# A change to a kernel

A Trainium2 kernel in Tile for eight cores. Each change is traced through the code before it is run; then its result is given, and at the end why.

## The inputs

From the reference program:

~~~python
D_MODEL = 1024
BATCH = 1
SEQ = 512
DEPTH = 2
N_MIXERS = 2
N_A_LAYERS = (DEPTH + 1) // 2
N_B_LAYERS = DEPTH // 2
RMS_EPS = 1e-6
NEG_INF = -1e30
A_GROUPS = ((128, 1), (512, 4), (2048, 16))
A_N_GROUPS = len(A_GROUPS)
A_HEADS = 16
A_HEAD_DIM = D_MODEL // A_HEADS
A_WIDTH = A_HEADS * A_HEAD_DIM
A_IN_WIDTH = A_N_GROUPS * 3 * A_WIDTH
ROPE_THETA = 10000.0
B_HEADS = 4
B_KEY_DIM = D_MODEL // 2 // B_HEADS
B_VAL_DIM = D_MODEL // B_HEADS
B_QK_WIDTH = B_HEADS * B_KEY_DIM
B_V_WIDTH = B_HEADS * B_VAL_DIM
B_GATE_RANK = 16
B_GATE_TAU = 16.0
B_CHUNK = 64
B_IN_WIDTH = 2 * B_QK_WIDTH + 2 * B_V_WIDTH + 2 * B_GATE_RANK
FFN_HIDDEN = -(-8 * D_MODEL // (3 * 256)) * 256
kernel_name = "hybrid_dilated_attn_gla_encoder"
_drawn_inputs = setup_float32
def setup_float32(seed: int = 0) -> dict:
    key = jax.random.key(0)
    ks = jax.random.split(key, 16)
    def nrm(k, shape, scale):
        return jax.random.normal(k, shape, jnp.float32) * scale
    return {
        "x": nrm(ks[0], (BATCH, SEQ, D_MODEL), 1.0),
        "attn_norm": 1.0 + nrm(ks[1], (DEPTH, D_MODEL), 0.02),
        "ffn_norm": 1.0 + nrm(ks[2], (DEPTH, D_MODEL), 0.02),
        "a_w_in": nrm(ks[3], (N_A_LAYERS, D_MODEL, A_IN_WIDTH), D_MODEL ** -0.5),
        "a_q_norm": 1.0 + nrm(ks[4], (N_A_LAYERS, A_N_GROUPS, A_HEAD_DIM), 0.02),
        "a_k_norm": 1.0 + nrm(ks[5], (N_A_LAYERS, A_N_GROUPS, A_HEAD_DIM), 0.02),
        "a_w_out": nrm(ks[6], (N_A_LAYERS, A_WIDTH, D_MODEL), A_WIDTH ** -0.5),
        "b_w_in": nrm(ks[7], (N_B_LAYERS, D_MODEL, B_IN_WIDTH), D_MODEL ** -0.5),
        "b_w_gate_f": nrm(ks[8], (N_B_LAYERS, B_GATE_RANK, B_QK_WIDTH), B_GATE_RANK ** -0.5),
        "b_gate_bias_f": nrm(ks[9], (N_B_LAYERS, B_QK_WIDTH), 0.1),
        "b_w_gate_b": nrm(ks[10], (N_B_LAYERS, B_GATE_RANK, B_QK_WIDTH), B_GATE_RANK ** -0.5),
        "b_gate_bias_b": nrm(ks[11], (N_B_LAYERS, B_QK_WIDTH), 0.1),
        "b_out_norm": 1.0 + nrm(ks[12], (N_B_LAYERS, B_HEADS, B_VAL_DIM), 0.02),
        "b_w_out": nrm(ks[13], (N_B_LAYERS, B_V_WIDTH, D_MODEL), B_V_WIDTH ** -0.5),
        "ffn_w_gate_up": nrm(ks[14], (DEPTH, D_MODEL, 2 * FFN_HIDDEN), D_MODEL ** -0.5),
        "ffn_w_down": nrm(ks[15], (DEPTH, FFN_HIDDEN, D_MODEL), FFN_HIDDEN ** -0.5),
    }
def setup_float32(seed=0):
    import zlib
    import numpy as np
    out = dict(_drawn_inputs(seed))
    spreads = {}
    factors = {'a_q_norm': 8.0,
     'a_k_norm': 8.0,
     'b_gate_bias_f': 3.728,
     'b_gate_bias_b': 3.617,
     'b_out_norm': 5.823}
    for name, (base, spread) in spreads.items():
        noise = np.random.default_rng([zlib.crc32(name.encode()), seed]).standard_normal(out[name].shape)
        drawn = base * np.exp(spread * noise) if base else spread * noise
        out[name] = __import__('jax').numpy.asarray(drawn.astype(out[name].dtype))
    for name, factor in factors.items():
        out[name] = (out[name] * factor).astype(out[name].dtype)
    return out
def setup_inputs():
    return {k: jnp.asarray(v).astype(jnp.bfloat16) for k, v in setup_float32(0).items()}
~~~

## The kernel

This version passes the check below. Parts that the changes do not touch are left out, as marked.

~~~python
import math
from contextlib import ExitStack
import ml_dtypes
import numpy as np
from concourse import bass, mybir
BF = mybir.dt.bfloat16
F16 = mybir.dt.float16
F32 = mybir.dt.float32
I32 = mybir.dt.int32
U16 = mybir.dt.uint16
AF = mybir.ActivationFunctionType
OP = mybir.AluOpType
AX = mybir.AxisListType
GROUPS = [list(range(8))]
ALL = ("core_a", "core_b", "hbm")
EPS = 1e-6
H = 352
def input_shard_spec():
    return {
        "ffn_norm": (None, ALL),
        "a_w_out": (None, None, ALL),
        "b_w_gate_f": (None, None, ("core_a", "core_b")),
        "b_gate_bias_f": (None, ("core_a", "core_b")),
        "b_w_gate_b": (None, None, ("core_a", "core_b")),
        "b_gate_bias_b": (None, ("core_a", "core_b")),
        "b_out_norm": (None, ("core_a", "core_b"), "hbm"),
        "b_w_out": (None, None, ALL),
        "ffn_w_down": (None, None, ALL),
    }
def _constants():
# ... lines 31 to 35 left out
    c["cos"] = np.tile(np.cos(ang), (4, 1))
    c["sin"] = np.tile(np.sin(ang), (4, 1))
# ... lines 38 to 50 left out
    tok = 4 * (q % 32) + q // 32
# ... lines 52 to 72 left out
    sel = np.tile((s <= t).astype(np.uint16), (1, 2))
# ... lines 74 to 79 left out
def kernel(tc, ins, outs):
    nc = tc.nc
    out = outs[0]
    V, A, PE, SP = nc.vector, nc.scalar, nc.tensor, nc.sync
    mm = PE.matmul
# ... lines 85 to 90 left out
    with tc.sbuf_pool(name="w", bufs=1) as W, tc.sbuf_pool(name="tmp", bufs=3) as T, tc.psum_pool(name="ps", bufs=8) as P:
        pool_a = ExitStack()
        WA = pool_a.enter_context(tc.sbuf_pool(name="wa", bufs=1))
        def wt(shape, dt, name, tag=None):
            return W.tile(shape, dt, name=name, **({} if tag is None else {"tag": tag}))
        def ps(name, dt=F32):
            return P.tile([128, 512 if dt == F32 else 1024], dt, name=name, tag="ps")
        def tmp(shape, dt, name, bufs=None):
            if bufs is None:
                size = shape[1] * (4 if dt == F32 else 2)
                tag, bufs = {2048: ("t2048", 5), 1024: ("t1024", 14), 512: ("t512", 6)}.get(size, (name, 3))
                return T.tile(shape, dt, name=name, tag=tag, bufs=bufs)
            return T.tile(shape, dt, name=name, bufs=bufs)
        x = ins["x"][0]
        xt = [WA.tile([128, 1024], BF, name=f"xt{a}") for a in range(4)]
# ... lines 106 to 108 left out
        k5 = WA.tile([128, 1280], F16, name="k5")
# ... lines 110 to 112 left out
        A.dma_start(out=grow[0:8, :], in_=attn_norm[0].rearrange("(k p) -> k p", p=128))
        A.dma_start(out=k5[:, 0:128], in_=d5[:, 0:128])
# ... lines 115 to 121 left out
        K = {}
# ... lines 123 to 134 left out
        for n_, i in enumerate(order):
            wA[i] = WA.tile([128, 8, 128], BF, name=f"wA{i}")
# ... lines 137 to 139 left out
        k2 = WA.tile([128, 4, 512], BF, name="k2")
        SP.dma_start(out=k2[:], in_=d2[:, :].rearrange("p (a b) -> p a b", a=4))
        xo = WA.tile([128, 4, 128], BF, name="xo")
# ... lines 143 to 150 left out
        def ffn_tiles(l, pool):
            wo[l] = pool.tile([128, 8, 128], BF, name=f"wo{l}")
            wgu[l] = pool.tile([128, 8, 2, H], BF, name=f"wgu{l}")
            wd[l] = pool.tile([128, 3, 8, 128], BF, name=f"wd{l}")
        ffn_tiles(0, W)
        def load_ffn(l):
            SP.dma_start(out=wo[l][:], in_=ins["a_w_out" if l == 0 else "b_w_out"][0].rearrange("(k p) c -> p k c", p=128))
            gu = ins["ffn_w_gate_up"][l].rearrange("(k p) c -> p k c", p=128)
            for i in range(2):
                SP.dma_start(out=wgu[l][:, :, i, :], in_=gu[:, :, bass.ds(pid * H + i * 2816, H)])
            dn = ins["ffn_w_down"][l].rearrange("(r h) c -> h r c", r=8)
            for m in range(3):
                n = 128 if m < 2 else 96
                SP.dma_start(out=wd[l][0:n, m], in_=dn[128 * m:128 * m + n])
        load_ffn(0)
        bw = ins["b_w_in"][0].rearrange("(k p) c -> p k c", p=128)
        wq = wt([128, 8, 128], BF, "wq")
        wkv = wt([128, 8, 3, 128], BF, "wkv")
        wr = wt([128, 8, 128], BF, "wr")
        wz = wt([128, 8, 32], BF, "wz")
        other = pid + 1 - 2 * (pid % 2)
        SP.dma_start(out=wz[:], in_=bw[:, :, 3072:3104])
# ... lines 173 to 176 left out
        SP.dma_start(out=wkv[:, :, 2, :], in_=bw[:, :, bass.ds(other * 128 + 1024, 128)])
        wgb = wt([33, 256], BF, "wgb")
        nc.gpsimd.memset(wgb[:], 0.0)
        SP.dma_start(out=wgb[0:16, 0:128], in_=ins["b_w_gate_f"][0])
        SP.dma_start(out=wgb[16:32, 128:256], in_=ins["b_w_gate_b"][0])
        SP.dma_start(out=wgb[32:33, 0:128], in_=ins["b_gate_bias_f"][:, :])
        SP.dma_start(out=wgb[32:33, 128:256], in_=ins["b_gate_bias_b"][:, :])
        k3 = wt([128, 256], U16, "k3")
        SP.dma_start(out=k3[:], in_=d3[:, :])
        epst = wt([128, 2], F32, "epst")
        nc.gpsimd.memset(epst[:, 0:1], EPS)
        nc.gpsimd.memset(epst[:, 1:2], -0.5 * math.log(128.0))
        v0 = WA.tile([128, 5, 128], F16, name="v0")
# ... lines 190 to 193 left out
        def evac(o_, i_):
            ev_i[0] += 1
            if ev_i[0] % 2:
                A.activation(o_, i_, AF.Copy)
            else:
                V.tensor_copy(o_, i_)
        cur = {}
        def open_collective(dsts):
            cur["stack"] = ExitStack()
            cur["cc"] = cur["stack"].enter_context(tc.collective(replica_groups=GROUPS, shared_outs=dsts, sems=len(dsts)))
            cur["n"] = 0
        def gather(dst, src, pat):
            cc = cur["cc"]
            sem = cc.sems[cur["n"]]
            cur["n"] += 1
            inc = cc.remote_dma_broadcast_einops(dst, src, remote_sem=sem, **pat)
            cc.wait_inc(sem, inc, acquire=[dst])
        AG = dict(repeat="R p f -> S p R f")
        A2A = dict(rearrange="R p S f -> S p R f")
        ORDERED = tc.manual_schedule(engines={mybir.EngineType.PE, mybir.EngineType.DVE, mybir.EngineType.Activation})
        stack = ExitStack()
        stack.enter_context(ORDERED)
        A.preload_act_table_set("natural_log_exp_and_others")
        wu = tmp([128, 512], BF, "wu")
        V.memset(wu[:], 0.0)
        wup = ps("wup")
        for i in range(13):
            mm(wup[:], wu[:, 0:128], wu[:], start=True, stop=True)
        gcol = wt([128, 14], F32, "gcol")
        gcol2 = wt([128, 4], F32, "gcol2")
        hn = WA.tile([128, 8, 512], F16, name="hn")
        st = tmp([128, 12], F32, "st")
        junk = [tmp([128, 1024], BF, "junk") for _ in range(2)]
        xn = [tmp([128, 1024], F16, "xn") for _ in range(4)]
        def rstd(a):
            A.activation(st[:, 4 + a:6 + a], st[:, a:a + 2], AF.Ln, scale=1.0 / 1024, bias=epst[:, 0:1])
            A.activation(st[:, 8 + a:10 + a], st[:, 4 + a:6 + a], AF.Exp, scale=-0.5)
        V.tensor_tensor_reduce(junk[0][:], xt[0][:], xt[0][:], 1.0, 0.0, OP.mult, OP.add, st[:, 0:1])
        A.activation(junk[1][:], xt[1][:], AF.Square, accum_out=st[:, 1:2])
        rstd(0)
        A.activation(junk[1][:], xt[3][:], AF.Square, accum_out=st[:, 3:4])
        V.tensor_tensor_reduce(junk[0][:], xt[2][:], xt[2][:], 1.0, 0.0, OP.mult, OP.add, st[:, 2:3])
        rstd(2)
        gps = ps("gps", BF)
        PE.transpose(gps[:, 0:14], grow[0:14, :], ident[0:14, 0:14])
        tps = [ps("tp", F16) for _ in range(4)]
        def x_tr(a):
            V.tensor_scalar(xn[a][:], xt[a][:], st[:, 8 + a:9 + a], None, op0=OP.mult)
        x_tr(0)
        x_tr(1)
        V.tensor_copy(gcol[:], gps[:, 0:14])
        V.tensor_scalar(gcol[:, 8:11], gcol[:, 8:11], 0.125, None, op0=OP.mult)
        x_tr(2)
        x_tr(3)
# ... lines 248 to 252 left out
        for k in range(8):
            src = tps[k // 2][:, 512 * (k % 2):512 * (k % 2) + 512]
            if k % 2 == 0:
                A.activation(hn[:, k, :], src, AF.Copy, scale=gcol[:, k:k + 1])
            else:
                V.tensor_scalar(hn[:, k, :], src, gcol[:, k:k + 1], None, op0=OP.mult)
        qk = {}
        qps, u12 = {}, {}
        kpad = WA.tile([128, 640], F16, name="kpad")
        nc.gpsimd.memset(kpad[:, 0:64], 0.0)
        nc.gpsimd.memset(kpad[:, 576:640], 0.0)
        def qk_mm(i):
            qps[i] = qp = ps("qp")
            for k in range(8):
                mm(qp[:], wA[i][:, k, :], hn[:, k, :], start=(k == 0), stop=(k == 7))
        def qk_tab(i):
            g, w = divmod(i, 3)
            gi = 8 + 3 * w + g
            cg = tmp([128, 512], F16, "cg")
            sg = tmp([128, 512], F16, "sg")
            V.tensor_scalar(cg[:], K5["cos"], gcol[:, gi:gi + 1], None, op0=OP.mult)
            V.tensor_scalar(sg[:], K5["sin"], gcol[:, gi:gi + 1], None, op0=OP.mult)
            u12[i] = (cg, sg)
        def qk_a(i):
            sq = tmp([128, 512], BF, "sq")
            A.activation(sq[:], qps[i][:], AF.Square)
            u1 = tmp([128, 512], F16, "u1")
            u2 = tmp([128, 512], F16, "u2")
            cg, sg = u12[i]
            V.tensor_tensor(u1[:], qps[i][:], cg[:], op=OP.mult)
            V.tensor_tensor(u2[:], qps[i][:], sg[:], op=OP.mult)
            u12[i] = (sq, u1, u2)
        def qk_b(i):
            sq, u1, u2 = u12[i]
            msp = ps("msp")
            mm(msp[:], K["bd"], sq[:], start=True, stop=True)
            rp = ps("rp")
            mm(rp[:], ident16, u1[:], start=True, stop=False)
            mm(rp[:], K5["rot"], u2[:], start=False, stop=True)
            u12[i] = (msp, rp)
        def qk_c(i):
# ... lines 294 to 302 left out
            qf = WA.tile([128, 512], F16, name=f"qf{i}")
# ... lines 304 to 316 left out
        v12 = WA.tile([128, 4, 256], F16, name="v12")
        hnp = hn[:].rearrange("q k (j p) -> q k p j", p=4)
        def v12_tile(p):
            vp = ps("vp")
            for i in range(2):
                for k in range(8):
                    mm(vp[:, 128 * i:128 * i + 128], hnp[:, k, p, :], wA[5 + 3 * i][:, k, :], start=(k == 0), stop=(k == 7))
            return lambda: evac(v12[:, p, :], vp[:, 0:256])
        def v0_tile(u):
            lo, hi = max(0, 128 * u - 64), min(512, 128 * u + 64)
            po = 64 if u == 0 else 0
            vp = ps("vp")
            n = hi - lo
            for k in range(8):
                mm(vp[po:po + n, 0:128], hn[:, k, lo:hi], wA[2][:, k, :], start=(k == 0), stop=(k == 7))
            return lambda: evac(v0[po:po + n, u, :], vp[po:po + n, 0:128])
        ev = v12_tile(0)
# ... lines 334 to 340 left out
        U = [dict(c=u // 4, pp=u // 2 % 2, h=u % 2) for u in range(8)]
        def at_score(u):
            c, pp, h = u["c"], u["pp"], u["h"]
            hs = slice(64 * h, 64 * h + 64)
            u["sc"] = sc = ps("sc")
            for i in range(4):
                p, b = 2 * pp + i // 2, 2 * c + i % 2
                mm(sc[32 * i:32 * i + 32, 0:256], qs[0, 0][hs, p, 32 * b:32 * b + 32], kpad[hs, 128 * b:128 * b + 256],
                   start=True, stop=True, skip_group_check=True)
            for g in (1, 2):
                for i in range(2):
                    mm(sc[64 * i:64 * i + 64, 128 + 128 * g:256 + 128 * g], qs[g, 0][hs, 2 * pp + i, 64 * c:64 * c + 64],
                       qs[g, 1][hs, 2 * pp + i, :], start=True, stop=True, skip_group_check=True)
        def at_max(u):
            u["nm"] = nm = tmp([128, 4], F32, "nm")
            u["ng"] = ng = tmp([128, 512], F32, "ng")
            V.tensor_tensor_reduce(ng[:], u["sc"][:], k2[:, 2 * u["c"] + u["pp"], :], -1.0, 3e38, OP.add, OP.min, nm[:, 0:1])
        def at_exp(u):
            nm = u["nm"]
            u["pe"] = pe = tmp([128, 512], F16, "pe")
            A.activation(pe[:], u["ng"][:], AF.Exp, scale=-1.0, bias=nm[:, 0:1], accum_out=nm[:, 1:2])
        def at_diag(u):
            nm = u["nm"]
            V.reciprocal(nm[:, 2:3], nm[:, 1:2])
            u["dg"] = dg = tmp([128, 128], F16, "dg")
            V.tensor_scalar(dg[:], ident16, nm[:, 2:3], None, op0=OP.mult)
        def at_pt(u):
            u["pt"] = pt = ps("pt")
            for i in range(4):
                mm(pt[:, 128 * i:128 * i + 128], u["pe"][:, 128 * i:128 * i + 128], u["dg"][:], start=True, stop=True)
            u["pts"] = pts = tmp([128, 512], F16, "pts")
            A.activation(pts[:], pt[:], AF.Copy)
        pos = {}
        def at_pv(u):
# ... lines 375 to 379 left out
            for i in range(2):
# ... lines 381 to 383 left out
                for b in range(2):
                    o = 64 * i + 32 * b
                    for w in range(2):
                        mm(po[hs, o:o + 32], v0[:, 2 * c + b + w, 64 * h:64 * h + 64], pts[:, 128 * w + o:128 * w + o + 32],
                           start=False, stop=(b == 1 and w == 1), skip_group_check=True)
            if h == 1:
                o = oca[2 * c + pp]
                V.tensor_copy(o[:], po[:, 0:128])
                gather(CA[c].eo[pp], o[:], AG)
        class Block:
            def __init__(self, dst, hf, gain, name):
                self.dst, self.hf, self.gain, self.name = dst, hf, gain, name
            def a(self):
                self.pay = wt([128, 130], BF, f"pay_{self.name}", f"pay_{self.name[1:]}")
                self.sq = tmp([128, 128], BF, "hsq")
                V.tensor_tensor(self.sq[:], self.hf, self.hf, op=OP.mult)
                A.activation(self.pay[:, 0:128], self.hf, AF.Copy, scale=self.gain)
            def b(self):
                sp = ps("sp")
                mm(sp[:, 0:1], self.sq[:], K["ones"][:, 0:1], start=True, stop=True)
                V.tensor_scalar(self.pay[:, 128:129], sp[:, 0:1], EPS / 8, None, op0=OP.add)
                V.scalar_tensor_tensor(self.pay[:, 129:130], sp[:, 0:1], EPS / 8, self.pay[:, 128:129], op0=OP.add, op1=OP.subtract)
                gather(self.dst, self.pay[:], AG)
        def scale_a(ev):
            b = ev.shape[1]
            ms = tmp([128, b], F32, "ms")
            V.tensor_reduce(ms[:], ev[:, :, :, 128:130], axis=AX.XY, op=OP.add)
            y = tmp([128, b], F32, "ny0")
            V.tensor_scalar(y[:].bitcast(I32), ms[:].bitcast(I32), -0.5, 1597463007.0, op0=OP.mult, op1=OP.add)
            for c_ in (-3.0, -12.0):
                t, z = tmp([128, b], F32, "nt"), tmp([128, b], F32, "ny")
                for s_ in range(b):
                    V.scalar_tensor_tensor(t[:, s_:s_ + 1], y[:, s_:s_ + 1], ms[:, s_:s_ + 1], y[:, s_:s_ + 1], op0=OP.mult, op1=OP.mult)
                for s_ in range(b):
                    V.scalar_tensor_tensor(z[:, s_:s_ + 1], t[:, s_:s_ + 1], c_, y[:, s_:s_ + 1], op0=OP.add, op1=OP.mult)
                y = z
            dgs = []
            for s_ in range(b):
                dg = tmp([128, 128], F32, "dgf")
                V.tensor_scalar(dg[:], identf, y[:, s_:s_ + 1], 1.0 / 16, op0=OP.mult, op1=OP.mult)
                dgs.append(dg)
            return dgs, y
        def scale_b(dgs):
            rp = ps("rbp")
            for s_, dg in enumerate(dgs):
                mm(rp[:, 128 * s_:128 * s_ + 128], onesf, dg[:], start=True, stop=True)
            return rp
        def hidden(m):
            return 128 if m < 2 else 96
        class Chunk:
            def __init__(self, l, n, slot, res, tiles):
                self.l, self.n, self.slot, self.res = l, n, slot, res
                self.eo, self.ev, self.ha = tiles
                self.hf = self.tile([128, n], F32, "hf")
                self.blocks = [Block(self.ev[:, i], self.hf[:, 128 * i:128 * i + 128], gcol2[:, 1 + l:2 + l], f"{l}{slot}{i}") for i in range(n // 128)]
            def tile(self, shape, dt, name):
                return wt(shape, dt, f"{name}_{self.l}{self.slot}", f"{name}_{self.slot}")
            def out_proj_a(self, i):
                op = ps("op")
                for r in range(8):
                    mm(op[:, 0:128], wo[self.l][:, r, :], self.eo[i][:, r, :], start=(r == 0), stop=(r == 7))
                hs = slice(128 * i, 128 * i + 128)
                V.tensor_tensor(self.hf[:, hs], op[:, 0:128], self.res[:, hs], op=OP.add)
                self.blocks[i].a()
            def out_proj_b(self, i):
                self.blocks[i].b()
            def gate_up(self, m):
                l, n, h = self.l, self.n, hidden(m)
                if m == 0:
                    self.hid = self.tile([128, 3, n], BF, "hid")
                    self.rb = self.tile([128, n], F32, "rb")
                    dgs, self.y = scale_a(self.ev)
                gp = ps("gp")
                up = gp if n == 128 else ps("up")
                o = 128 if n == 128 else 0
                for i, t in enumerate((gp[0:h, 0:n], up[0:h, o:o + n])):
                    for r in range(8):
                        mm(t.rearrange("q (a b) -> q a b", b=128), wgu[l][:, r, i, 128 * m:128 * m + h], self.ev[:, :, r, 0:128],
                           start=(r == 0), stop=(r == 7))
                if m == 0:
                    rp = scale_b(dgs)
                    A.activation(self.rb[:], rp[:, 0:n], AF.Copy)
                gs = tmp([128, n], BF, "gs")
                V.tensor_tensor(gs[0:h, :], gp[0:h, 0:n], self.rb[0:h, :], op=OP.mult)
                sl = tmp([128, n], BF, "sl")
                A.activation(sl[0:h, :], gs[0:h, :], AF.Silu)
                V.tensor_tensor(self.hid[0:h, m, :], up[0:h, o:o + n], sl[0:h, :], op=OP.mult)
                gather(self.ha[0:h, m], self.hid[0:h, m, :], AG)
            def down(self, ms=(0, 1, 2)):
                if ms[0] == 0:
                    self.dp = ps("dp")
                for m in ms:
                    h = hidden(m)
                    for r in range(8):
                        mm(self.dp[:, 0:self.n], wd[self.l][0:h, m, r, :], self.ha[0:h, m, r, :], start=(m == 0 and r == 0),
                           stop=(m == 2 and r == 7), skip_group_check=True)
            def add(self, out_):
                yt = tmp([128, self.n], F32, "yt")
                V.tensor_tensor(yt[:], self.dp[:, 0:self.n], self.rb[:], op=OP.mult)
                for i in range(self.n // 128):
                    hs = slice(128 * i, 128 * i + 128)
                    V.tensor_tensor(out_[:, hs], yt[:, hs], self.hf[:, hs], op=OP.add)
            def down_t(self, ms=(0, 1, 2)):
                b = self.n // 128
                if ms[0] == 0:
                    self.dt = [ps("dt") for _ in range(b)]
                for m in ms:
                    h = hidden(m)
                    for s_ in range(b):
                        for r in range(8):
                            mm(self.dt[s_][:, 0:128], self.ha[0:h, m, r, 128 * s_:128 * s_ + 128], wd[self.l][0:h, m, r, :],
                               start=(m == 0 and r == 0), stop=(m == 2 and r == 7), skip_group_check=True)
            def residual_t(self):
                b = self.n // 128
                t = ps("hft")
                for s_ in range(b):
                    PE.transpose(t[:, 128 * s_:128 * s_ + 128], self.hf[:, 128 * s_:128 * s_ + 128], identf)
                self.hft = self.tile([128, self.n], F32, "hft")
                A.activation(self.hft[:], t[:, 0:self.n], AF.Copy)
                self.yr = self.tile([128, b], F32, "yr")
                V.tensor_scalar(self.yr[:], self.y[:], 1.0 / 16, None, op0=OP.mult)
            def finish(self, ef, tok):
                b = self.n // 128
                pf = self.tile([128, b, 128], BF, "pf")
                for s_ in range(b):
                    V.scalar_tensor_tensor(pf[:, s_, :], self.dt[s_][:, 0:128], self.yr[:, s_:s_ + 1], self.hft[:, 128 * s_:128 * s_ + 128],
                                           op0=OP.mult, op1=OP.add)
                gather(ef, pf[:], dict(repeat="R p t f -> S p t R f"))
                SP.dma_start(out=out[0, tok:tok + self.n, :].rearrange("(t p) (r f) -> p t r f", p=128, r=8), in_=ef)
        h2 = wt([128, 512], F32, "h2")
        evb = wt([128, 2, 2, 8, 130], BF, "evb")
        oca = [wt([128, 128], BF, f"oca{i}") for i in range(4)]
        dsts, CA = [], []
        for c in range(2):
            eo = wt([128, 2, 8, 128], BF, f"eo0{c}", f"eo{c}")
            ev = wt([128, 2, 8, 130], BF, f"ev0{c}", f"ev{c}")
            ha = wt([128, 3, 8, 256], BF, f"ha0{c}", f"ha{c}")
            C = Chunk(0, 256, c, xres[:, 256 * c:256 * c + 256], ([eo[:, 0], eo[:, 1]], ev, ha))
            C.next = [Block(evb[:, c, i], h2[:, 256 * c + 128 * i:256 * c + 128 * i + 128], gcol2[:, 0:1], f"b{c}{i}") for i in range(2)]
            CA.append(C)
            dsts += [eo[:, 0], eo[:, 1], ev[:, 0], ev[:, 1], ha[:, 0], ha[:, 1], ha[0:96, 2], evb[:, c, 0], evb[:, c, 1]]
        open_collective(dsts)
        out_steps = {7: lambda: CA[0].out_proj_a(0), 8: lambda: CA[0].out_proj_b(0),
                     9: lambda: CA[0].out_proj_a(1), 10: lambda: CA[0].out_proj_b(1)}
        extra = {0: 1, 1: 2, 2: 3}
        for s_ in range(11):
            if s_ < 8:
                at_score(U[s_])
                at_max(U[s_])
            if s_ in extra:
                vev = v12_tile(extra[s_])
            if 1 <= s_ < 9:
                at_diag(U[s_ - 1])
            if 2 <= s_ < 10:
                at_pt(U[s_ - 2])
            if s_ < 8:
# ... lines 540 to 544 left out
            if s_ == 5:
                xps = ps("xps", BF)
                for p in range(4):
                    PE.transpose(xps[:, 128 * p:128 * p + 128], xo[:, p, :], ident)
                A.activation(xres[:].rearrange("q (c p j) -> q p c j", c=2, p=4), xps[:, 0:512].rearrange("q (p c j) -> q p c j", p=4, c=2), AF.Copy)
                gps2 = ps("gps2", BF)
                PE.transpose(gps2[:, 0:4], grow2[0:4, :], ident[0:4, 0:4])
                V.tensor_copy(gcol2[:], gps2[:, 0:4])
            if s_ in out_steps:
                out_steps[s_]()
        A.preload_act_table(AF.Silu)
        def next_a(C):
            c = C.slot
            C.add(h2[:, 256 * c:256 * c + 256])
            for b in C.next:
                b.a()
        def next_b(C):
            for b in C.next:
                b.b()
        pools = ExitStack()
        BW = dict(z=(lambda r: wz[:, r, :], 32), r=(lambda r: wr[:, r, :], 128), q=(lambda r: wq[:, r, :], 128),
                  k=(lambda r: wkv[:, r, 0, :], 128), v=(lambda r: wkv[:, r, 1, :], 128), x=(lambda r: wkv[:, r, 2, :], 128))
        pool_a.close()
        WB = pools.enter_context(tc.sbuf_pool(name="wb", bufs=1, reuse_waits="tile"))
        class Half:
            def __init__(self, c):
                self.c = c
                self.t = {n_: WB.tile([128, 256], BF, name=f"{n_}T{c}") for n_ in "qkvx"}
                self.t["z"] = WB.tile([33, 256], BF, name=f"zT{c}")
                self.t["r"] = WB.tile([128, 256], F32, name=f"rT{c}")
                nc.gpsimd.memset(self.t["z"][32:33, :], 1.0)
                self.la = WB.tile([128, 2, 256], BF, name=f"la{c}")
                self.qt = WB.tile([128, 2, 256], BF, name=f"qt{c}")
                self.kt = WB.tile([128, 2, 256], BF, name=f"kt{c}")
                self.kv = WB.tile([128, 2, 3, 128], BF, name=f"kv{c}")
                self.ke = WB.tile([128, 2, 2, 128], BF, name=f"ke{c}")
                self.dec = WB.tile([128, 2, 2, 2], F32, name=f"dec{c}")
                self.am = WB.tile([128, 256], BF, name=f"am{c}")
                self.sr = WB.tile([128, 256], BF, name=f"sr{c}")
                self.ps = {}
            def start(self):
                self.dgs, _ = scale_a(evb[:, self.c])
            def mm(self, names):
                t = ps("bp")
                for i, n_ in enumerate(names):
                    lhs, n = BW[n_]
                    for r in range(8):
                        mm(t[0:n, 256 * i:256 * i + 256].rearrange("q (a b) -> q a b", b=128), lhs(r), evb[:, self.c, :, r, 0:128],
                           start=(r == 0), stop=(r == 7))
                    self.ps[n_] = t[0:n, 256 * i:256 * i + 256]
            def scale(self):
                rp = scale_b(self.dgs)
                self.rb = tmp([128, 256], F32, "rbB")
                A.activation(self.rb[:], rp[:, 0:256], AF.Copy)
            def ev(self, names):
                for n_ in names:
                    n = 32 if n_ == "z" else 128
                    V.tensor_tensor(self.t[n_][0:n, :].rearrange("q (w p j) -> q p w j", w=2, p=4),
                                    self.ps[n_].rearrange("q (p w j) -> q p w j", p=4, w=2),
                                    self.rb[0:n, :].rearrange("q (p w j) -> q p w j", p=4, w=2), op=OP.mult)
            def gates(self):
                gp = ps("gatep")
                for w in range(2):
                    mm(gp[:, 256 * w:256 * w + 256], self.t["z"][0:33, 128 * w:128 * w + 128], wgb[:], start=True, stop=True)
                ab = tmp([128, 512], F32, "ab")
                A.activation(ab[:], gp[:], AF.Abs)
                mn = tmp([128, 512], F32, "mn")
                V.tensor_scalar(mn[:], gp[:], 0.0, None, op0=OP.min)
                ex = tmp([128, 512], F32, "ex")
                A.activation(ex[:], ab[:], AF.Exp, scale=-1.0)
                l1 = tmp([128, 512], F32, "l1")
                A.activation(l1[:], ex[:], AF.Ln, bias=1.0)
                self.mn, self.l1 = mn, l1
            def gates2(self):
                V.tensor_tensor(self.la[:], self.mn[:].rearrange("q (a b) -> q a b", a=2),
                                self.l1[:].rearrange("q (a b) -> q a b", a=2), op=OP.subtract)
            def tokens(self):
                for w in range(2):
                    t = ps("kvp", BF)
                    for i, n_ in enumerate("kvx"):
                        PE.transpose(t[:, 128 * i:128 * i + 128], self.t[n_][:, 128 * w:128 * w + 128], ident)
                    V.tensor_copy(self.kv[:, w], t[:, 0:384].rearrange("q (a b) -> q a b", a=3))
            def decay(self):
                la = self.la
                bp = ps("bcum")
                for d in range(2):
                    for w in range(2):
                        o = 256 * d + 128 * w
                        mm(bp[:, o:o + 128], la[:, w, 128 * d:128 * d + 128], K["m1" if d == 0 else "m2"], start=True, stop=True)
                sp = ps("suf")
                for d in range(2):
                    for w in range(2):
                        o = 256 * d + 128 * w
                        mm(sp[:, o:o + 128], K["m3" if d == 0 else "m4"], la[:, w, 128 * d:128 * d + 128], start=True, stop=True)
                tot = ps("tot")
                for w in range(2):
                    for d in range(2):
                        o = 4 * w + 2 * d
                        mm(tot[:, o:o + 2], la[:, w, 128 * d:128 * d + 128], K["mt"][:, 2 * d:2 * d + 2], start=True, stop=True)
                self.en = en = tmp([128, 512], BF, "en")
                self.ep = ep = tmp([128, 512], BF, "ep")
                self.es = es = tmp([128, 512], BF, "es")
                A.activation(en[:], bp[:], AF.Exp, scale=-1.0)
                A.activation(ep[:], bp[:], AF.Exp, bias=epst[:, 1:2])
                A.activation(es[:], sp[:], AF.Exp)
                A.activation(self.dec[:], tot[:, 0:8].rearrange("q (a b c) -> q a b c", a=2, b=2), AF.Exp)
            def mults(self):
                for o_, i_, e_ in ((self.kt, self.t["k"], self.en), (self.qt, self.t["q"], self.ep)):
                    V.tensor_tensor(o_[:], i_[:].unsqueeze(1).to_broadcast([128, 2, 256]),
                                    e_[:].rearrange("q (a b) -> q a b", a=2), op=OP.mult)
            def ends(self):
                V.tensor_tensor(self.ke[:], self.kv[:, :, 0, :].unsqueeze(1).to_broadcast([128, 2, 2, 128]),
                                self.es[:].rearrange("q (a b c) -> q a b c", a=2, b=2), op=OP.mult)
            def intra(self):
                ap = ps("ap")
                for d in (1, 0):
                    for w in range(2):
                        ws = slice(128 * w, 128 * w + 128)
                        mm(ap[:, 256 * d + 128 * w:256 * d + 128 * w + 128], self.kt[:, d, ws], self.qt[:, d, ws], start=True, stop=True)
                A.activation(self.am[:], ap[:, 256:512], AF.Copy)
                V.copy_predicated(self.am[:], k3[:], ap[:, 0:256])
            def silu_r(self):
                rT = self.t["r"]
                rc = tmp([128, 256], F32, "rc")
                V.tensor_scalar(rc[:], rT[:], -80.0, None, op0=OP.max)
                A.activation(rc[:], rc[:], AF.Exp, scale=-1.0)
                A.activation(rc[:], rc[:], AF.Ln, bias=1.0)
                A.activation(rc[:], rc[:], AF.Exp, scale=-1.0)
                V.scalar_tensor_tensor(self.sr[:], rT[:], gcol2[:, 3:4], rc[:], op0=OP.mult, op1=OP.mult)
            def kvs(self, d, w):
                kp = ps("kvs")
                mm(kp[:, 0:256], self.ke[:, d, w, :], self.kv[:, w, 1:3, :], start=True, stop=True)
                return kp[:, 0:256]
            def out_mm(self):
                self.op = op = ps("opp")
                for e in range(2):
                    for w in range(2):
                        ws = slice(128 * w, 128 * w + 128)
                        jobs = [(self.kv[:, w, 1 + e, :], self.am[:, ws])]
                        for d in range(2):
                            if (d, 2 * self.c + w) in sx:
                                jobs.append((sx[d, 2 * self.c + w][:, 128 * e:128 * e + 128], self.qt[:, d, ws]))
                        o = 256 * e + 128 * w
                        for i, (l_, r_) in enumerate(jobs):
                            mm(op[:, o:o + 128], l_, r_, start=(i == 0), stop=(i == len(jobs) - 1))
                sq = tmp([128, 512], BF, "sq")
                A.activation(sq[:], op[:], AF.Square)
                msp = ps("omsp")
                for e in range(2):
                    mm(msp[:, 0:256], K["o256"], sq[:, 256 * e:256 * e + 256], start=(e == 0), stop=(e == 1))
                ln = tmp([128, 256], F32, "lnB")
                A.activation(ln[:], msp[:, 0:256], AF.Ln, bias=epst[:, 0:1])
                self.rq = tmp([128, 256], BF, "rqB")
                A.activation(self.rq[:], ln[:], AF.Exp, scale=-0.5)
            def out_ev(self, dst):
                V.tensor_tensor(self.sr[:], self.sr[:], self.rq[:], op=OP.mult)
                V.tensor_tensor(dst.rearrange("q (w j p) -> q w p j", w=2, p=4),
                                self.op[:, 0:256].rearrange("q (w p j) -> q w p j", w=2, p=4),
                                self.sr[:].rearrange("q (w p j) -> q w p j", w=2, p=4), op=OP.mult)
        sx = {}
        def state(name, prev, dec, kp):
            t = WB.tile([128, 256], F32, name=name)
            if prev is None:
                V.tensor_copy(t[:], kp)
            else:
                V.scalar_tensor_tensor(t[:], prev[:], dec, kp, op0=OP.mult, op1=OP.add)
            return t
        def enter(d, w, st):
            sx[d, w] = WB.tile([128, 256], BF, name=f"sx{d}{w}")
            A.activation(sx[d, w][:], st[:], AF.Copy, scale=G[w // 2].dec[:, w % 2, d, 1:2])
        G = [Half(c) for c in range(2)]
        def f1():
            A.preload_act_table_set("natural_log_exp_and_others")
            g = G[0]
            g.start()
            g.mm("zr")
            g.scale()
            g.mm("q")
            g.ev("zr")
        def f2():
            g = G[0]
            g.gates()
            g.mm("k")
        def f3():
            g, n = G
            g.ev("qk")
            g.silu_r()
            g.gates2()
            g.mm("vx")
            g.decay()
            g.ev("vx")
            g.tokens()
            g.mults()
            n.start()
            n.mm("zr")
            g.intra()
            n.scale()
        C0, C1 = CA
        C1.out_proj_a(0)
        C0.gate_up(0)
        C1.out_proj_b(0)
        C1.out_proj_a(1)
        C0.gate_up(1)
        C1.out_proj_b(1)
        C0.gate_up(2)
        C1.gate_up(0)
        C0.down()
        next_a(C0)
        C1.gate_up(1)
        next_b(C0)
        C1.gate_up(2)
        C1.down((0, 1))
        f1()
        C1.down((2,))
        next_a(C1)
        f2()
        next_b(C1)
        f3()
        cur["stack"].close()
        ffn_tiles(1, WB)
        V.memset(wo[1][0:1, 0, 0:1], 0.0)
        V.memset(wgu[1][0:1, 0, 0:2, 0:1], 0.0)
        V.memset(wd[1][0:1, :, 0, 0:1], 0.0)
        load_ffn(1)
        g, n = G
        n.ev("z")
        n.mm("q")
        n.gates()
        n.ev("r")
        g.ends()
        n.mm("k")
        n.ev("qk")
        s1 = state("sf1", None, None, g.kvs(0, 0))
        n.silu_r()
        n.gates2()
        n.mm("vx")
        s2 = state("sf2", s1, g.dec[:, 1, 0, 0:1], g.kvs(0, 1))
        kb1 = state("kb1", None, None, g.kvs(1, 1))
        enter(0, 1, s1)
        n.decay()
        n.ev("vx")
        n.tokens()
        n.mults()
        n.ends()
        enter(0, 2, s2)
        n.intra()
        t2 = state("sb2", None, None, n.kvs(1, 1))
        enter(1, 2, t2)
        s3 = state("sf3", s2, n.dec[:, 0, 0, 0:1], n.kvs(0, 0))
        enter(0, 3, s3)
        t1 = state("sb1", t2, n.dec[:, 0, 1, 0:1], n.kvs(1, 0))
        t0 = state("sb0", t1, g.dec[:, 1, 1, 0:1], kb1[:])
        ob = [wt([128, 256], BF, f"ob{c}") for c in range(2)]
        dsts, CB = [], []
        eo0, eo1 = [wt([128, 2, 8, 128], BF, f"eo1{c}", f"eo{c}") for c in range(2)]
        ev0, ev1 = [wt([128, 2, 8, 130], BF, f"ev1{c}", f"ev{c}") for c in range(2)]
        ha0, ha1 = wt([128, 2, 3, 8, 128], BF, "ha10", "ha0"), wt([128, 3, 8, 256], BF, "ha11", "ha1")
        ef0, ef1 = [wt([128, 2, 8, 128], BF, f"ef{c}") for c in range(2)]
        resn = []
        for c in range(2):
            r_ = wt([128, 256], F32, f"resn{c}")
            nc.gpsimd.tensor_copy(r_[:].rearrange("q (j p) -> q j p", p=4), h2[:, 256 * c:256 * c + 256].rearrange("q (p j) -> q j p", p=4))
            resn.append(r_)
        CX = Chunk(1, 256, 1, resn[1][:], ([eo1[:, 0], eo1[:, 1]], ev1, ha1))
        CY = [Chunk(1, 128, f"y{i}", resn[0][:, 128 * i:128 * i + 128], ([eo0[:, i]], ev0[:, i:i + 1], ha0[:, i])) for i in range(2)]
        for C in (CX, *CY):
            dsts += C.eo + [b.dst for b in C.blocks] + [C.ha[0:hidden(m), m] for m in range(3)]
        open_collective(dsts + [ef1[:], ef0[:, 0:1], ef0[:, 1:2]])
        n.out_mm()
        enter(1, 1, t1)
        enter(1, 0, t0)
        g.out_mm()
        n.out_ev(ob[1][:])
        for i in range(2):
            gather(CX.eo[i], ob[1][:, 128 * i:128 * i + 128], AG)
        g.out_ev(ob[0][:])
        for i in range(2):
            gather(CY[i].eo[0], ob[0][:, 128 * i:128 * i + 128], AG)
        A.preload_act_table(AF.Silu)
        Y0, Y1 = CY
        CX.out_proj_a(0)
        CX.out_proj_a(1)
        CX.out_proj_b(0)
        CX.out_proj_b(1)
        Y0.out_proj_a(0)
        Y1.out_proj_a(0)
        Y0.out_proj_b(0)
        Y1.out_proj_b(0)
        CX.gate_up(0)
        CX.gate_up(1)
        CX.gate_up(2)
        CX.residual_t()
        Y0.gate_up(0)
        Y0.gate_up(1)
        Y0.gate_up(2)
        CX.down_t()
        CX.finish(ef1[:], 256)
        Y0.residual_t()
        Y1.gate_up(0)
        Y1.gate_up(1)
        Y1.gate_up(2)
        Y1.residual_t()
        Y0.down_t()
        Y0.finish(ef0[:, 0:1], 0)
        Y1.down_t((0, 1))
        Y1.down_t((2,))
        Y1.finish(ef0[:, 1:2], 128)
        cur["stack"].close()
        stack.close()
        pools.close()
~~~

## The check

Each version is built for the chip and then run in the instruction-level simulator with its race detector on. The run must end, and the outputs must be finite and agree with the reference within bounds. A version can fail by a data race, a semaphore race, a deadlock, NaN or inf, wrong values, a read of memory that it has not written, or a refusal by the build. The simulator fills memory that was never written with NaN and refuses most reads of bytes that still belong to an earlier tile. Tile gives a tile its slot at its first write; tiles of one tag take their slots in the order in which the code first writes them, while other ready work may be reordered; a deadlock over slots is found when the kernel is built. The race detector takes semaphore waits and drains, with what follows from them, as order. Queue order serves between TensorE's matmuls and transposes, except in the row-tile case below; on another engine it does not order a compute instruction's write after an earlier compute instruction's read, whatever the distance. It also counts as data races, when nothing orders them, two engines on one PSUM bank and 32-partition quadrant, reads included; two matmuls from different row tiles of one tiling mode into one bank and quadrant; and two Pool instructions in which different Q7 cores both read or both write the same 16 partitions, the cores being counted from each operand's start partition. A wait on an engine's compute instruction covers its earlier compute instructions. Most reads of SBUF or PSUM bytes last written under another tensor's name are refused, padding included.

## Change 1, to the kernel above

~~~diff
--- before.py
+++ after.py
@@ -214,8 +214,12 @@
         stack = ExitStack()
         stack.enter_context(ORDERED)
         A.preload_act_table_set("natural_log_exp_and_others")
-        wu = tmp([128, 512], BF, "wu")
+        wu = wt([128, 512], BF, "wu")
         V.memset(wu[:], 0.0)
+        def warm(n):
+            t = ps("warm")
+            for _ in range(n):
+                mm(t[:, 0:128], wu[:, 0:128], wu[:, 0:128], start=True, stop=True)
         wup = ps("wup")
         for i in range(13):
             mm(wup[:], wu[:, 0:128], wu[:], start=True, stop=True)
@@ -447,7 +451,7 @@
                 self.blocks[i].a()
             def out_proj_b(self, i):
                 self.blocks[i].b()
-            def gate_up(self, m):
+            def gate_up(self, m, mid=None):
                 l, n, h = self.l, self.n, hidden(m)
                 if m == 0:
                     self.hid = self.tile([128, 3, n], BF, "hid")
@@ -460,6 +464,8 @@
                     for r in range(8):
                         mm(t.rearrange("q (a b) -> q a b", b=128), wgu[l][:, r, i, 128 * m:128 * m + h], self.ev[:, :, r, 0:128],
                            start=(r == 0), stop=(r == 7))
+                    if i == 0 and mid is not None:
+                        mid()
                 if m == 0:
                     rp = scale_b(dgs)
                     A.activation(self.rb[:], rp[:, 0:n], AF.Copy)
@@ -523,8 +529,8 @@
             CA.append(C)
             dsts += [eo[:, 0], eo[:, 1], ev[:, 0], ev[:, 1], ha[:, 0], ha[:, 1], ha[0:96, 2], evb[:, c, 0], evb[:, c, 1]]
         open_collective(dsts)
-        out_steps = {7: lambda: CA[0].out_proj_a(0), 8: lambda: CA[0].out_proj_b(0),
-                     9: lambda: CA[0].out_proj_a(1), 10: lambda: CA[0].out_proj_b(1)}
+        out_steps = {6: lambda: CA[0].out_proj_a(0), 7: lambda: CA[0].out_proj_b(0),
+                     8: lambda: CA[0].out_proj_a(1), 9: lambda: CA[0].out_proj_b(1)}
         extra = {0: 1, 1: 2, 2: 3}
         for s_ in range(11):
             if s_ < 8:
@@ -687,8 +693,12 @@
                         o = 256 * e + 128 * w
                         for i, (l_, r_) in enumerate(jobs):
                             mm(op[:, o:o + 128], l_, r_, start=(i == 0), stop=(i == len(jobs) - 1))
-                sq = tmp([128, 512], BF, "sq")
-                A.activation(sq[:], op[:], AF.Square)
+                self.sq = tmp([128, 512], BF, "sq")
+                A.activation(self.sq[:], op[:], AF.Square)
+                self.os = tmp([128, 256], F32, "os")
+                V.tensor_tensor(self.os[:], op[:, 0:256], self.sr[:], op=OP.mult)
+            def out_rms(self):
+                sq = self.sq
                 msp = ps("omsp")
                 for e in range(2):
                     mm(msp[:, 0:256], K["o256"], sq[:, 256 * e:256 * e + 256], start=(e == 0), stop=(e == 1))
@@ -697,10 +707,9 @@
                 self.rq = tmp([128, 256], BF, "rqB")
                 A.activation(self.rq[:], ln[:], AF.Exp, scale=-0.5)
             def out_ev(self, dst):
-                V.tensor_tensor(self.sr[:], self.sr[:], self.rq[:], op=OP.mult)
                 V.tensor_tensor(dst.rearrange("q (w j p) -> q w p j", w=2, p=4),
-                                self.op[:, 0:256].rearrange("q (w p j) -> q w p j", w=2, p=4),
-                                self.sr[:].rearrange("q (w p j) -> q w p j", w=2, p=4), op=OP.mult)
+                                self.os[:].rearrange("q (w p j) -> q w p j", w=2, p=4),
+                                self.rq[:].rearrange("q (w p j) -> q w p j", w=2, p=4), op=OP.mult)
         sx = {}
         def state(name, prev, dec, kp):
             t = WB.tile([128, 256], F32, name=name)
@@ -709,91 +718,91 @@
             else:
                 V.scalar_tensor_tensor(t[:], prev[:], dec, kp, op0=OP.mult, op1=OP.add)
             return t
-        def enter(d, w, st):
-            sx[d, w] = WB.tile([128, 256], BF, name=f"sx{d}{w}")
-            A.activation(sx[d, w][:], st[:], AF.Copy, scale=G[w // 2].dec[:, w % 2, d, 1:2])
+        def enter(d, w, st, eng=None):
+            sx[d, w] = t = WB.tile([128, 256], BF, name=f"sx{d}{w}")
+            sc = G[w // 2].dec[:, w % 2, d, 1:2]
+            if eng is None:
+                A.activation(t[:], st, AF.Copy, scale=sc)
+            else:
+                V.tensor_scalar(t[:], st, sc, None, op0=OP.mult)
         G = [Half(c) for c in range(2)]
-        def f1():
-            A.preload_act_table_set("natural_log_exp_and_others")
-            g = G[0]
-            g.start()
-            g.mm("zr")
-            g.scale()
-            g.mm("q")
-            g.ev("zr")
-        def f2():
-            g = G[0]
-            g.gates()
-            g.mm("k")
-        def f3():
-            g, n = G
-            g.ev("qk")
-            g.silu_r()
-            g.gates2()
-            g.mm("vx")
-            g.decay()
-            g.ev("vx")
-            g.tokens()
-            g.mults()
-            n.start()
-            n.mm("zr")
-            g.intra()
-            n.scale()
         C0, C1 = CA
         C1.out_proj_a(0)
+        C1.out_proj_b(0)
         C0.gate_up(0)
-        C1.out_proj_b(0)
         C1.out_proj_a(1)
-        C0.gate_up(1)
-        C1.out_proj_b(1)
+        C0.gate_up(1, lambda: C1.out_proj_b(1))
         C0.gate_up(2)
-        C1.gate_up(0)
+        for m in range(3):
+            C1.gate_up(m)
         C0.down()
         next_a(C0)
-        C1.gate_up(1)
+        C1.down((0,))
         next_b(C0)
-        C1.gate_up(2)
-        C1.down((0, 1))
-        f1()
-        C1.down((2,))
+        C1.down((1, 2))
+        A.preload_act_table_set("natural_log_exp_and_others")
         next_a(C1)
-        f2()
+        warm(12)
         next_b(C1)
-        f3()
         cur["stack"].close()
+        g, n = G
         ffn_tiles(1, WB)
+        g.start()
+        g.mm("zr")
+        g.scale()
+        g.ev("z")
+        n.mm("zr")
+        g.gates()
+        g.ev("r")
+        n.start()
+        n.scale()
+        g.mm("q")
+        n.ev("z")
+        n.gates()
+        n.ev("r")
+        g.gates2()
+        g.ev("q")
+        n.mm("q")
+        g.mm("k")
         V.memset(wo[1][0:1, 0, 0:1], 0.0)
         V.memset(wgu[1][0:1, 0, 0:2, 0:1], 0.0)
         V.memset(wd[1][0:1, :, 0, 0:1], 0.0)
         load_ffn(1)
-        g, n = G
-        n.ev("z")
-        n.mm("q")
-        n.gates()
-        n.ev("r")
+        g.decay()
+        g.ev("k")
+        n.gates2()
+        n.ev("q")
+        n.mm("k")
+        g.mults()
+        g.mm("vx")
+        n.decay()
+        n.ev("k")
+        g.intra()
+        n.mults()
+        g.ev("vx")
+        n.mm("vx")
+        g.silu_r()
+        g.tokens()
+        n.intra()
         g.ends()
-        n.mm("k")
-        n.ev("qk")
+        n.ev("vx")
+        n.silu_r()
         s1 = state("sf1", None, None, g.kvs(0, 0))
-        n.silu_r()
-        n.gates2()
-        n.mm("vx")
+        enter(0, 1, s1[:])
+        n.tokens()
+        n.ends()
         s2 = state("sf2", s1, g.dec[:, 1, 0, 0:1], g.kvs(0, 1))
-        kb1 = state("kb1", None, None, g.kvs(1, 1))
-        enter(0, 1, s1)
-        n.decay()
-        n.ev("vx")
-        n.tokens()
-        n.mults()
-        n.ends()
-        enter(0, 2, s2)
-        n.intra()
-        t2 = state("sb2", None, None, n.kvs(1, 1))
-        enter(1, 2, t2)
+        enter(0, 2, s2[:])
+        t2p = n.kvs(1, 1)
+        enter(1, 2, t2p)
+        t2 = state("sb2", None, None, t2p)
         s3 = state("sf3", s2, n.dec[:, 0, 0, 0:1], n.kvs(0, 0))
-        enter(0, 3, s3)
+        enter(0, 3, s3[:], V)
         t1 = state("sb1", t2, n.dec[:, 0, 1, 0:1], n.kvs(1, 0))
-        t0 = state("sb0", t1, g.dec[:, 1, 1, 0:1], kb1[:])
+        enter(1, 1, t1[:], V)
+        kb1 = g.kvs(1, 1)
+        t0 = state("sb0", t1, g.dec[:, 1, 1, 0:1], kb1)
+        enter(1, 0, t0[:], V)
         ob = [wt([128, 256], BF, f"ob{c}") for c in range(2)]
         dsts, CB = [], []
         eo0, eo1 = [wt([128, 2, 8, 128], BF, f"eo1{c}", f"eo{c}") for c in range(2)]
@@ -811,9 +820,9 @@
             dsts += C.eo + [b.dst for b in C.blocks] + [C.ha[0:hidden(m), m] for m in range(3)]
         open_collective(dsts + [ef1[:], ef0[:, 0:1], ef0[:, 1:2]])
         n.out_mm()
-        enter(1, 1, t1)
-        enter(1, 0, t0)
         g.out_mm()
+        n.out_rms()
+        g.out_rms()
         n.out_ev(ob[1][:])
         for i in range(2):
             gather(CX.eo[i], ob[1][:, 128 * i:128 * i + 128], AG)
@@ -830,25 +839,13 @@
         Y1.out_proj_a(0)
         Y0.out_proj_b(0)
         Y1.out_proj_b(0)
-        CX.gate_up(0)
-        CX.gate_up(1)
-        CX.gate_up(2)
-        CX.residual_t()
-        Y0.gate_up(0)
-        Y0.gate_up(1)
-        Y0.gate_up(2)
-        CX.down_t()
-        CX.finish(ef1[:], 256)
-        Y0.residual_t()
-        Y1.gate_up(0)
-        Y1.gate_up(1)
-        Y1.gate_up(2)
-        Y1.residual_t()
-        Y0.down_t()
-        Y0.finish(ef0[:, 0:1], 0)
-        Y1.down_t((0, 1))
-        Y1.down_t((2,))
-        Y1.finish(ef0[:, 1:2], 128)
+        for C in (CX, Y0, Y1):
+            for m in range(3):
+                C.gate_up(m)
+        for C, ef, tok in ((CX, ef1[:], 256), (Y0, ef0[:, 0:1], 0), (Y1, ef0[:, 1:2], 128)):
+            C.residual_t()
+            C.down_t()
+            C.finish(ef, tok)
         cur["stack"].close()
         stack.close()
         pools.close()
~~~

### Trace

1. Hunks in diff order.
- Warm-up: `wu` moves from tag `t1024` to a `W` tile of 1024 bytes. `warm(n)` is added, writing one "ps" tile.
- `gate_up` gains `mid`, run after the gate matmuls.
- `out_steps` goes from steps 7..10 to 6..9.
- `out_mm` is split: `self.sq`, a new fp32 `self.os` (1024 bytes, tag `t1024`), and `out_rms`. `out_ev` reads `os` and `rq`.
- `enter` takes an AP and an optional DVE path.
- `f1`, `f2`, `f3` go. The layer-A tail and both halves are reordered, touching "ps", `t2048`, `t1024` and collective semaphores. `kb1` becomes a PSUM AP, and `enter(1, 2, t2p)` reads PSUM.
- The `out_mm`/`out_rms` calls are reordered.
- The last block runs all nine `gate_up` calls, then `residual_t`, `down_t` and `finish` per chunk.

2. `wu` and `warm`. `V.memset(wu[:], 0.0)` writes all 512 columns before either reader. `warm(12)` writes `t[:, 0:128]`, each matmul with `start=True, stop=True`, and nothing reads it. The twelve are TensorE instructions on one tile position, so queue order serves. The "ps" slot is released after the last. `W` grows by 1 KiB while `WB` loses the 1 KiB `kb1` state. Closed.

3. `mid`. Only `C0.gate_up(1, lambda: C1.out_proj_b(1))` uses it. There n = 256, so `gp` and `up` are separate tiles, and the writes go `gp`, `sp`, `up`. Does the slot order differ from the call order? It does, but slots are given at first write. `sp` is read by two DVE instructions placed before the `gs` product, neither of which needs `up`. Closed. `C1.out_proj_a(1)` precedes it and writes `pay` and `sq`.

4. `out_steps` at 6..9. `out_proj_a(0)` reads `xres` and `gcol2`, both written in the `if s_ == 5:` block. At step 6 it also reads `eo[0]`, filled by the gather of unit 1 (c=0, pp=0, h=1). The at_pv call lines are left out; the wait is in `cc.wait_inc(sem, inc, acquire=[dst])`, so an early placement would cost time, provided that the call is earlier in the code.

5. Semaphore count of the first collective. There are 9 `dsts` per chunk, 18 in all. Gathers: 4 from attention, 4 from `out_proj_b`, 6 from `gate_up`, 4 from `next_b`, again 18. Each takes its own `cc.sems[cur["n"]]`, and every core runs the same order. `evb` is now read wholly after `cur["stack"].close()`; its last gather, in `next_b(C1)`, stands before the close and carries its own acquire.

6. `t2048` (5 slots) with `n.gates()` before `g.gates2()`. g writes ab, mn, ex, l1. n writes ab into the fifth slot. n.mn takes the slot of g.ab, which is free after g.ex is computed. n.ex takes the slot of g.ex, free after g.l1. The live set is then g.mn, g.l1, n.ab, n.mn, n.ex: five. n.l1 needs one more, and n.ab is released once n.ex is computed, earlier on ScalarE. Slots come from a free pool, so it fits with none to spare. `g.gates2()` then frees g.mn and g.l1.

7. `t1024` (14 slots). Live together at most: two `rbB`, six of en/ep/es, two `rc`. By `out_mm` most are gone, and two `sq`, two `os` and two `lnB` arrive. No shortage.

8. The output split. `self.os` is `op * sr`; `sr` is written by `silu_r`, called for both halves before `n.out_mm()`. `out_ev` multiplies `os` by `rq` with the same index pattern, so the product is the old one regrouped. `op` is read by ScalarE (Square) and DVE, two engines on one bank; Tile serializes such pairs within a tensor. Values close.

9. States. `enter(1, 2, t2p)` scales the PSUM product by n.dec on ScalarE, then `state("sb2", ...)` copies it on DVE: same tile, same serialization. `state("sb0", t1, ..., kb1)` has one tensor input in PSUM and `prev` in SBUF. The Trainium skill's PSUM page allows VectorE at most one PSUM tensor input, so this is legal. The six `sx` entries used by `out_mm`, (0,1), (0,2), (0,3), (1,0), (1,1), (1,2), are all written before it. Decay indices match the removed lines.

10. The last block. What does deferring `residual_t` keep alive? `residual_t` reads `self.y[:]` into `yr`. `self.y` comes from `dgs, self.y = scale_a(self.ev)` at m = 0. Inside, `t, z = tmp([128, b], F32, "nt"), tmp([128, b], F32, "ny")` runs twice and ends with `y = z`, so the returned `y` is the second "ny" tile. Its size is 8 bytes (b = 2) or 4 (b = 1), outside the size table, so `(name, 3)` gives tag "ny" three slots.

11. Trips by hand, with earlier "ny" tiles dead. C0, C1 and the halves never read `y` after the `dgf` tiles are made.
- `CX.gate_up(0)`: z1 in slot 1, z2 in slot 2. z1 is dead after z2 is written. z2 is CX.y, held for `CX.residual_t`.
- `Y0.gate_up(0)`: z1 in slot 3, z2 in slot 1. z2 is Y0.y, held for `Y0.residual_t`.
- `Y1.gate_up(0)`: z1 in slot 3. Now z2 needs a slot.
At that point slot 2 is CX.y, slot 1 is Y0.y, and slot 3 is Y1's z1, which the very instruction writing z2 reads as `y[:, s_:s_ + 1]`.

12. Can any of the three be freed first? z1 is released only after z2's write. CX.y and Y0.y are released by `V.tensor_scalar(self.yr[:], self.y[:], 1.0 / 16, None, op0=OP.mult)`, a DVE instruction written after all nine `gate_up` calls. DVE is in `tc.manual_schedule(engines={...})`, so that read cannot move ahead of Y1's z2. The choice of slot numbers is immaterial: three live tiles fill three slots. The removed order ran `CX.residual_t()` before `Y0.gate_up(0)` and `Y0.residual_t()` before `Y1.gate_up(0)`, holding at most one old `y`.

13. Other tiles of the block. `rb`, `hid` and `hf` carry per-slot tags (1, y0, y1). `dgf` is in `t512` and dies in `scale_b`. "nt" tiles die within `scale_a`; "ny0" dies after the first round. PSUM `dt` tiles are read by `finish` right after each `down_t`. Only "ny" runs out.

14. Weighing. The "ny" shortage is a cycle over slots on every schedule, since DVE order is fixed: Y1's z2 waits for a release that stands behind it in the same queue. The build looks for such cycles, so it comes before any simulated fault. The tight place in step 6 fits. The forecast is a deadlock found when the kernel is built.

Verdict before the run: it deadlocks (chance of passing: 4 in 100).

### Result

The version deadlocked.

~~~text
concourse.bass_interp.DeadlockException: Deadlock detected!
Tile ny_2033 (needed by I-2035, InstTensorScalarPtr from kernel.py::422) is waiting for a slot of tag 'ny' (without tag= or offset=, a tile's tag is its name) of pool 'tmp' (bufs=3); all of that tag's slots are held by ny_1843, ny_1942, ny_2029.
If the tiles on a line above must be live at the same time, raise bufs= for their tag or give some of them another tag.
Core 0, ins I-2037, InstTensorScalarPtr from kernel.py::427 deadlocked waiting for instruction I-2035, InstTensorScalarPtr from kernel.py::422 to complete in instruction I-2037
Core 0, ins I-2056, InstMatmult from kernel.py::433 deadlocked waiting for instruction I-2037, InstTensorScalarPtr from kernel.py::427 to complete in instruction I-2056
Core 0, ins I-2057, InstActivation from kernel.py::471 deadlocked waiting for instruction I-2056, InstMatmult from kernel.py::433 to complete in instruction I-2057
Core 0, ins I-2059, InstTensorTensor from kernel.py::473 deadlocked waiting for instruction I-2057, InstActivation from kernel.py::471 to complete in instruction I-2059
Core 0, ins I-2059, InstTensorTensor from kernel.py::473 deadlocked waiting for instruction I-2037, InstTensorScalarPtr from kernel.py::427 to start in instruction I-2059
Core 0, ins I-2061, InstActivation from kernel.py::475 deadlocked waiting for instruction I-2059, InstTensorTensor from kernel.py::473 to complete in instruction I-2061
Core 0, ins I-2061, InstActivation from kernel.py::475 deadlocked waiting for instruction I-2057, InstActivation from kernel.py::471 to start in instruction I-2061
Core 0, ins I-2062, InstTensorTensor from kernel.py::476 deadlocked waiting for instruction I-2061, InstActivation from kernel.py::475 to complete in instruction I-2062
Core 0, ins I-2062, InstTensorTensor from kernel.py::476 deadlocked waiting for instruction I-2059, InstTensorTensor from kernel.py::473 to start in instruction I-2062
[cut]
~~~

## Trying a fix

Steps 11 and 12 found it: `ny_2033`, Y1's second round, needs a fourth slot while `ny_1843` and `ny_1942` are CX.y and Y0.y and `ny_2029` is Y1's z1. The deferred `residual_t` calls set it off. Four slots keep the new order.

~~~diff
--- before.py
+++ after.py
@@ -416,5 +416,5 @@
             V.tensor_scalar(y[:].bitcast(I32), ms[:].bitcast(I32), -0.5, 1597463007.0, op0=OP.mult, op1=OP.add)
             for c_ in (-3.0, -12.0):
-                t, z = tmp([128, b], F32, "nt"), tmp([128, b], F32, "ny")
+                t, z = tmp([128, b], F32, "nt"), tmp([128, b], F32, "ny", 4)
                 for s_ in range(b):
                     V.scalar_tensor_tensor(t[:, s_:s_ + 1], y[:, s_:s_ + 1], ms[:, s_:s_ + 1], y[:, s_:s_ + 1], op0=OP.mult, op1=OP.mult)
~~~

At the peak CX.y, Y0.y, z1 and z2 of Y1 hold exactly four slots; no later `scale_a` follows, and each `residual_t` frees one. Every "ny" tile comes from this line, so the tag has one bufs. The added slot is 4 or 8 bytes of data plus padding, a small risk for the space total. A data race or other fault hidden behind the deadlock remains the larger risk, though the other tiles of the block die early or have their own tags. Chance of passing: 87 in 100.

The patched version passed the check.

The pass confirms that four slots hold the live "ny" tiles and that the added slot fits; the patched version was not run on a chip. It cures the fault and keeps the whole regrouping. It gives up one slot, which the tag's largest tile sets at 8 bytes plus padding. Another place to mend is `gate_up` at m = 0, where `yr` could be computed right after `scale_a`, releasing each y early.

## Why change 1 failed

A tile keeps its slot until its last use, read or write, has run, so a tag needs as many slots as tiles that the fixed engine order keeps live at once. That order comes from `tc.manual_schedule`, which includes DVE. Before the change, `CX.residual_t()` stood before `Y0.gate_up(0)`, and `Y0.residual_t()` before `Y1.gate_up(0)`, so three slots were enough. A deadlock over slots is found when the kernel is built, so nothing reaches a chip.

The trace in hindsight. Steps 10 to 12 decided it and hold. Recounted: 18 gathers for 18 semaphores in the first collective, six `sx` entries, and five live `t2048` tiles at the tight place of step 6.

Step 4 rested on the left-out `at_pv` call lines. The pass of the patched version settles, for the simulator, the doubts closed in steps 2 to 9, which that version shares. No second fault showed.

To carry over. When calls are regrouped under a manual engine order, list each small tile whose last reader moves behind later allocations of its tag, and count the live ones, the helper's own intermediate included, against `bufs`.
